# A change to a kernel

A Trainium2 kernel in raw Bass. Each change is traced through the code before it is run; then its result is given, and at the end why.

## The inputs

From the reference program:

~~~python
D_MODEL = 1024
BATCH = 1
SEQ = 512
DEPTH = 2
CONV_DIM = 512
CONV_WIDTH = 3
RET_HEADS = 4
RET_HEAD_DIM = 128
RET_DIM = RET_HEADS * RET_HEAD_DIM
GLA_HEADS = 4
GLA_KEY_HEAD_DIM = 64
GLA_VAL_HEAD_DIM = 128
GLA_KEY_DIM = GLA_HEADS * GLA_KEY_HEAD_DIM
GLA_VAL_DIM = GLA_HEADS * GLA_VAL_HEAD_DIM
GLA_GATE_RANK = 16
GLA_GATE_TAU = 16.0
N_BRANCHES = 3
CHUNK = 64
D_FF = (((8 * D_MODEL + 2) // 3 + 255) // 256) * 256
ROPE_BASE = 10000.0
EPS = 1e-6
IN_COLS = 3 * CONV_DIM + 4 * RET_DIM + 2 * GLA_KEY_DIM + 2 * GLA_VAL_DIM + GLA_GATE_RANK + N_BRANCHES * D_MODEL
DEPTH_2 = 1
HEAD_DIM = 64
D_MIX = D_MODEL
N_HEADS_A = (D_MIX // 2) // HEAD_DIM
N_KV_A = 2
N_HEADS_B = (D_MIX // 2) // HEAD_DIM
DILATED_CONFIGS = ((128, 1), (512, 4), (2048, 16))
Q_BLOCK = 128
GRID_W = 64
ROPE_THETA = 10000.0
D_FF_2 = 2816
NEG_INF = -1e30
A_Q = N_HEADS_A * HEAD_DIM
A_KV = N_KV_A * HEAD_DIM
B_QKV = N_HEADS_B * HEAD_DIM
QKV_COLS = A_Q + 2 * A_KV + 3 * B_QKV
def setup_inputs(seed=0):
    out = dict(first_inputs(seed))
    for name, value in second_inputs(seed + 1).items():
        if name != "x":
            out[name + "_2"] = value
    return out
def setup_inputs(seed=0):
    import zlib
    import numpy as np
    out = dict(_drawn_inputs(seed))
    spreads = {}
    factors = {'ffn1_pre_g_2': 7.795,
     'ffn1_post_g_2': 8.0,
     'mix_pre_g_2': 4.294,
     'mix_post_g_2': 21.3,
     'q_norm_g_2': 8.0,
     'k_norm_g_2': 8.0,
     'ffn2_pre_g_2': 36.863,
     'ffn2_post_g_2': 51.389}
    for name, (base, spread) in spreads.items():
        noise = np.random.default_rng([zlib.crc32(name.encode()), seed]).standard_normal(out[name].shape)
        drawn = base * np.exp(spread * noise) if base else spread * noise
        out[name] = __import__('jax').numpy.asarray(drawn.astype(out[name].dtype))
    for name, factor in factors.items():
        out[name] = (out[name] * factor).astype(out[name].dtype)
    return out
~~~

## The kernel

This version passes the check below. Parts that the changes do not touch are left out, as marked.

~~~python
import math
from contextlib import ExitStack
import numpy as np
import concourse.bass as bass
from concourse import mybir
F32 = mybir.dt.float32
F32R = mybir.dt.float32r
I32 = mybir.dt.int32
U32 = mybir.dt.uint32
ACT = mybir.ActivationFunctionType
ALU = mybir.AluOpType
AX = mybir.AxisListType
CONSTS = 16 * 4
EXP_LN = "natural_log_exp_and_others"
P = 128
T = 512
TT = T // P
D = 1024
# ... lines 19 to 26 left out
NEG = -1e30
# ... lines 28 to 35 left out
RING = 4
RAW = 2
AHEAD = RING - 1
# ... lines 39 to 48 left out
N_QKV = 18
# ... lines 50 to 78 left out
class Outs:
    def __init__(self, quads, s=0):
        self.quads, self.s = quads, s
    def bank(self, e):
        return (self.s + e) % 4
# ... lines 84 to 88 left out
    def __init__(self, sem, per, credit=0):
        self.sem, self.per, self.credit = sem, per, credit
    def upto(self, inst, n):
        return inst * self.per + (self.credit + n)
# ... lines 93 to 120 left out
def build(nc, dram):
    ctx = ExitStack()
    with ctx:
        top = [(nc.sbuf_base + 127) // 128 * 128]
        def place(name, shape, dt=F32, offset=None):
            size = 4 * math.prod(shape[1:])
            if offset is None:
                offset = top[0]
                top[0] += (size + 31) // 32 * 32
                assert top[0] <= nc.sbuf_usable_end, name
            return nc.alloc_sbuf_tensor_at(name, shape, dt, offset=offset)
        x = place("x", [P, KD, T])
        u_hi_at = top[0]
        u_hi = place("u_hi", [P, KD, T], F32R)
        u_lo = place("u_lo", [P, KD, T], F32R)
# ... lines 136 to 155 left out
        wait_cell = place("wait_cell", [P, 2 * len(UNITS)])
        scratch_at = top[0]
        S = [place(f"scratch{i}", [P, T]) for i in range(5)]
        arena = top[0]
        KB = 1024
        place("arena", [P, 88 * KB // 4])
        def region(name, shape, kb, dt=F32):
            assert kb * KB + 4 * math.prod(shape[1:]) <= 88 * KB, name
            return place(name, shape, dt, arena + int(kb * KB))
        sq_x = region("sq_x", [P, KD, T], 0)
        mix_out = region("mix_out", [P, KD, T], 0)
        ffn_out = place("ffn_out", [P, KD, T], F32, u_hi_at)
# ... lines 168 to 172 left out
        g_v = region("g_v", [P, TT, GVAL], 36)
# ... lines 174 to 192 left out
        r_v = region("r_v", [P, TT, RET], 80)
# ... lines 194 to 198 left out
        yb_lo = region("yb_lo", [P, 4, T], 40, F32R)
        mg_hi = region("mg_hi", [P, KD, T], 48, F32R)
        mg_lo = region("mg_lo", [P, KD, T], 64, F32R)
        hid_hi = region("hid_hi", [P, FT, T], 0, F32R)
        hid_lo = region("hid_lo", [P, FT, T], 44, F32R)
# ... lines 204 to 209 stand in the diff
        bias = region("bias", [P, TT, T], 36)
        rope_tab = region("rope_tab", [P, 4, T], 44)
        heads = region("heads", [P, TT, D], 52)
        prob = region("prob", [P, 3, T], 68)
        prob_t = region("prob_t", [P, 2, T], 74)
# ... lines 215 to 226 left out
        ps = [ctx.enter_context(nc.psum_tensor(f"bank{b}", [P, T], F32)) for b in range(8)]
        def sem(name):
            return ctx.enter_context(nc.semaphore(name))
        consts_in = sem("consts_in")
        gains_in = sem("gains_in")
        positions_in = sem("positions_in")
        x_in = [sem(f"x_in{i}") for i in range(X_PARTS)]
        stored = sem("stored")
# ... lines 235 to 240 stand in the diff
        block_done = sem("block_done")
        drained = [sem(f"drained{b}") for b in range(8)]
        filled = [sem(f"filled{b}") for b in range(8)]
        def ev(name, per, credit=0):
            return Event(sem(name), per, credit)
# ... lines 246 to 284 left out
        mg_hi_ev = ev("mg_hi_done", KD)
        mg_lo_ev = ev("mg_lo_done", KD)
        silu_f = ev("silu_f", FT)
        act_f = ev("act_f", FT)
        hid_hi_ev = ev("hid_hi_done", FT)
# ... lines 290 to 295 stand in the diff
        ang_step = sem("ang_step")
        trig_done = sem("trig_done")
        trig_tab = sem("trig_tab")
        side_table, side_per = side_banks()
        def side(key, li=None):
            b, n = side_table[key]
            return Use(ps[b], drained[b], filled[b], n if li is None else li * side_per[b] + n)
        def layer_outs(li):
            return Outs(li * (OUT_LAYER // 4))
        def result(ou, e):
            b = ou.bank(e)
            return Use(ps[b], drained[b], None, ou.uses(e))
        def one(i):
            return slice(i, i + 1) if isinstance(i, int) else bass.ds(i, 1)
# ... lines 310 to 315 left out
        def pe_block(pe, bl, p, ou, e, in_hi, in_lo, k0=0, kn=KD, first=True, last=True, each_k=None):
            b, s = ou.bank(e), bl.slot(p)
            pe.wait_ge(lo_split, bl.n(p) + (RAW + 1))
            if first:
                pe.wait_ge(drained[b], ou.uses(e) + 1)
            for k in range(kn):
                if each_k is not None:
                    each_k(k)
                w = slice(k * P, (k + 1) * P)
                mm = three(ps[b][:, :], w_hi[:, s, w], w_lo[:, s, w], in_hi[:, k0 + k, :], in_lo[:, k0 + k, :],
                           first and k == 0, last and k == kn - 1)
            mm.then_inc(block_done, 1)
        def pe_pair(pe, bl, p, ou, e, in_hi, in_lo, in_ready, inst):
            for i in range(2):
                pe.wait_ge(lo_split, bl.n(p + i) + (RAW + 1))
                pe.wait_ge(drained[ou.bank(e + i)], ou.uses(e + i) + 1)
            for k in range(KD):
                pe.wait_ge(in_ready.sem, in_ready.upto(inst, k + 1))
                w = slice(k * P, (k + 1) * P)
                for i in range(2):
                    s = bl.slot(p + i)
                    mm = three(ps[ou.bank(e + i)][:, :], w_hi[:, s, w], w_lo[:, s, w], in_hi[:, k, :], in_lo[:, k, :],
# ... lines 338 to 340 left out
        def pe_values(pe, bl, p, ou, e):
            for q in range(4):
                s = bl.slot(p + q)
                pe.wait_ge(lo_split, bl.n(p + q) + (RAW + 1))
                for k2 in range(2):
                    k = 2 * q + k2
                    w = slice(k2 * T, (k2 + 1) * T)
                    for t in range(TT):
                        if k == 0:
                            pe.wait_ge(drained[ou.bank(e + t)], ou.uses(e + t) + 1)
                        tok = slice(t * P, (t + 1) * P)
# ... lines 352 to 377 left out
        def act_split(act, bl, p):
            act.wait_ge(raw_in[bl.raw(p)], bl.raw_uses(p) * 16 + 16)
            act.wait_ge(block_done, bl.n(p) + 1)
            nc.scalar.activation(w_hi[:, bl.slot(p), :], raw[:, bl.raw(p), :], ACT.Copy).then_inc(hi_split, 1)
        def dve_split(dve, bl, p):
            dve.wait_ge(hi_split, bl.n(p) + 1)
            nc.vector.tensor_tensor(w_lo[:, bl.slot(p), :], raw[:, bl.raw(p), :],
                                    w_hi[:, bl.slot(p), :].bitcast(F32), ALU.subtract).then_inc(lo_split, 1)
        def act_pre(act, s, gains, tiles=range(KD)):
            for k in tiles:
                act.wait_ge(x_ready.sem, x_ready.upto(s, k + 1))
                nc.scalar.activation(u_hi[:, k, :], x[:, k, :], ACT.Copy, scale=gains[:, k:k + 1]).then_inc(u_hi_ev.sem, 1)
                nc.scalar.activation(sq_x[:, k, :], x[:, k, :], ACT.Square).then_inc(sq_done.sem, 1)
        def act_rsqrt(act, key, li=None, half=False):
# ... lines 392 to 394 left out
            nc.scalar.activation(r[:, :], use.mem[:, :], ACT.Ln, scale=four / D, bias=four * EPS).then_inc(use.drained, 1)
# ... lines 396 to 398 left out
        def act_rsqrt_tm(act, key, li=None):
            use = side(key, li)
            act.wait_ge(use.filled, use.n + 1)
            nc.scalar.activation(r_tm[:, :], use.mem[:, 0:2 * TT:2], ACT.Ln, scale=1.0 / D, bias=EPS).then_inc(use.drained, 1)
# ... lines 403 to 405 left out
        def dve_low(dve, s, gains, k):
            dve.wait_ge(u_hi_ev.sem, u_hi_ev.upto(s, k + 1))
            nc.vector.scalar_tensor_tensor(u_lo[:, k, :], x[:, k, :], gains[:, k:k + 1],
                                           u_hi[:, k, :].bitcast(F32), ALU.mult, ALU.subtract).then_inc(u_lo_ev.sem, 1)
# ... lines 410 to 416 left out
        def act_out(act, s, m, bl, p, ou, e):
# ... lines 418 to 420 left out
            nc.scalar.activation(sq_m[m % 2][:, :], ps[ou.bank(e)][:, :], ACT.Square).then_inc(out_sq.sem, 1)
# ... lines 422 to 431 left out
        def dve_between(dve, s, ou, e, out, next_gains=None):
# ... lines 433 to 452 left out
        def pe_ffn(pe, s, f, bl, ou, pre, post, li=None):
# ... lines 454 to 473 left out
        def act_ffn(act, s, f, bl, ou, pre, post, li=None, half=False, next_gains=None):
            def up(j):
                b, o = turn(bl, ou, j, N_UP, N_UP)
                for i in range(2):
# ... lines 478 to 481 left out
                    act.wait_ge(drained[o.bank(2 * i)], o.uses(2 * i) + 2)
# ... lines 483 to 487 left out
                    nc.scalar.activation(hid_hi[:, one(j * 2 + i), :], flat(f_a[i]), ACT.Copy).then_inc(hid_hi_ev.sem, 1)
# ... lines 489 to 501 left out
        def dve_ffn(dve, s, f, bl, ou, post_gains, next_gains=None):
            def up(j):
                b, o = turn(bl, ou, j, N_UP, N_UP)
                for i in range(2):
                    dve_split(dve, b, 2 * i + AHEAD)
                    if isinstance(j, int) and i == 0:
                        dve_split(dve, b, 1 + AHEAD)
# ... lines 509 to 512 left out
                    if not isinstance(j, int) or i > 0:
                        dve_split(dve, b, 2 * i + 1 + AHEAD)
# ... lines 515 to 518 left out
                    dve.wait_ge(drained[o.bank(2 * i + 1)], o.uses(2 * i + 1) + 2)
                    nc.vector.tensor_tensor(f_a[i][:, :], f_a[i][:, :], r[:, :], ALU.mult).then_inc(act_f.sem, 1)
                    dve.wait_ge(hid_hi_ev.sem, hid_hi_ev.upto(f, j * 2 + (i + 1)))
                    nc.vector.tensor_tensor(hid_lo[:, one(j * 2 + i), :], flat(f_a[i]),
                                            hid_hi[:, one(j * 2 + i), :].bitcast(F32), ALU.subtract).then_inc(hid_lo_ev.sem, 1)
# ... lines 524 to 527 left out
            for m in range(KD):
                for q in range(3):
                    if next_gains is not None or 3 * m + q + AHEAD < 3 * KD:
                        dve_split(dve, b1, 3 * m + q + AHEAD)
# ... lines 532 to 545 left out
        def head_rows(h):
            return slice(HD * (h % 2), HD * (h % 2) + HD)
        def tok(i, n=1):
            return slice(i * P, (i + n) * P)
        def rope_tile(i):
# ... lines 551 to 556 stand in the diff
        block = ctx.enter_context(nc.Block())
        @block.sync
        def _(sp):
            sp.dma_start(pos_i[:, :], dram["positions"].to_broadcast([P, T])).then_inc(positions_in, 16)
            sp.dma_start(inv_freq[:, :], dram["inv_freq"]).then_inc(positions_in, 16)
            sp.dma_start(par2[:, :], dram["par2"]).then_inc(gains_in, 16)
            for i in range(X_PARTS):
                part = slice(i * KD // X_PARTS, (i + 1) * KD // X_PARTS)
                sp.dma_start(x[:, part, :], dram["x"][:, part, :]).then_inc(x_in[i], 16)
            def load(bl, p, col, size):
                if isinstance(col, int):
                    src = dram["weights"][:, col:col + size]
                else:
                    src = dram["weights"][:, bass.ds(sp.snap(col), size)]
                sp.wait_ge(lo_split, bl.n(p) + 1)
                sp.dma_start(raw[:, bl.raw(p), 0:size], src).then_inc(raw_in[bl.raw(p)], 16)
            def ffn(bl, col):
                with sp.Fori(0, UP_TURNS) as j:
# ... lines 575 to 577 left out
                with sp.Fori(0, DOWN_TURNS) as j:
# ... lines 579 to 583 left out
            with sp.Fori(0, LAYERS) as li:
                bl, col = Blocks(li * (N_LAYER // 4)), li * COLS_LAYER
                for i in range(N_HEAD):
                    load(bl, i, col + i * BLK, BLK)
                    if i == RV + 3:
                        src = side("out3", li)
                        sp.wait_ge(src.drained, src.n + 2)
                        sp.dma_start(ret_mask[:, :, :], dram["ret_mask"]).then_inc(masks_in, 16)
                with sp.Fori(0, GATE_TURNS) as j:
# ... lines 593 to 601 left out
                ffn(b.on(KD), col + (c + KD * BLK))
            bl, col = Blocks(LAYERS * (N_LAYER // 4)), LAYERS * COLS_LAYER
            ffn(bl, col)
            bl, col = bl.on(N_FFN), col + COLS_FFN
            for i in range(N_QKV + KD):
# ... lines 607 to 614 stand in the diff
                    sp.wait_ge(x_last, LAST_DVE.index(k) + 1)
                else:
                    sp.wait_ge(x_ready.sem, x_ready.upto(7, k + 1 - sum(v < k for v in LAST_DVE)))
                sp.dma_start(dram["out"][:, k, :], x[:, k, :]).then_inc(stored, 16)
            sp.wait_ge(stored, 16 * KD)
        @block.gpsimd
        def _(pool):
            credits = [(lo_split, RAW), (block_done, RING)] + [(d, 1) for d in drained]
# ... lines 623 to 628 left out
            with pool.Fori(0, LAYERS) as li:
# ... lines 630 to 634 left out
                for i in range(8):
                    to = (r_q if i < 4 else r_k)[:, i % 4, :]
# ... lines 637 to 639 left out
                    pool.wait_ge(drained[ou.bank(RQ + i)], ou.uses(RQ + i) + 2)
                    nc.gpsimd.tensor_tensor(to, rot_in[:, i % 2, :], ret_cos[:, :], ALU.mult).then_inc(rot_c.sem, 1)
                    pool.wait_ge(rot_z.sem, rot_z.upto(li, i + 1))
                    pool.wait_ge(rot_c.sem, rot_c.upto(li, i + 1))
                    nc.gpsimd.tensor_tensor(to, to, rot_s[:, i % 2, :], ALU.add).then_inc(rot_y.sem, 1)
                pool_post(pool, li * 2, mix_out)
# ... lines 646 to 652 stand in the diff
                    pool.wait_ge(q_n.sem, q_n.upto(0, i + 1))
                else:
                    pool.wait_ge(drained[ou.bank(e)], ou.uses(e) + 2)
                nc.gpsimd.tensor_tensor(to, q_in[:, i % 3, :], rope_tab[:, tab, :], ALU.mult).then_inc(rope_c.sem, 1)
                src = side(f"rope{i}")
                pool.wait_ge(src.drained, src.n + 2)
                pool.wait_ge(rope_c.sem, rope_c.upto(0, i + 1))
                nc.gpsimd.tensor_tensor(to, to, q_s[:, i % 2, :], ALU.add).then_inc(rope_y.sem, 1)
# ... lines 661 to 663 left out
        def _(pe):
            def unit(u, li):
                lev, t = UNITS[u]
                if lev == 1:
                    for e in range(4):
                        pe.wait_ge(drained[layer_outs(li).bank(GQ + e)], layer_outs(li).uses(GQ + e) + 2)
# ... lines 670 to 673 left out
                for i, key in enumerate(level_keys(u)):
                    use = side(key, li)
                    pe.wait_ge(use.drained, use.n + 1)
                    if lev == 1:
                        for kt in range(TT):
                            mm = nc.tensor.matmul(use.mem[:, tok(kt)], k[head_rows(i), tok(kt)], q[head_rows(i), tok(kt)],
                                                  start=True, stop=True)
                    else:
                        tiles = [i] if lev == 512 else [0, 2] if lev == 256 else range(TT)
                        n = T // 2 // len(tiles)
                        for c, kt in enumerate(tiles):
                            cols = slice(c * n, (c + 1) * n)
                            mm = nc.tensor.matmul(by_head(use.mem)[:, :, cols], k[:, tok(kt)], by_head(q)[:, :, cols],
                                                  start=True, stop=True)
                    mm.then_inc(use.filled, 1)
            def gla_out(h, li):
                if h % 2 == 0:
                    for t in range(TT):
                        pe.wait_ge(drained[layer_outs(li).bank(GV + t)], layer_outs(li).uses(GV + t) + 2)
# ... lines 693 to 697 left out
                def add(kt, qt, n, s, first=False, last=False):
                    return nc.tensor.matmul(use.mem[:, tok(qt, n)], g_v[:, kt, tok(h)], s, start=first, stop=last)
                for i in range(TT):
# ... lines 701 to 705 left out
            def ret_scores(h, li):
# ... lines 707 to 709 left out
                nc.tensor.matmul(use.mem[:, :], r_k[:, h, tok(0)], r_q[:, h, :], start=True, stop=True).then_inc(use.filled, 1)
# ... lines 711 to 713 left out
                nc.tensor.matmul(use.mem[:, 384:512], r_k[:, h, tok(3)], r_q[:, h, tok(3)], start=True, stop=True).then_inc(use.filled, 1)
                use = side(f"s{h}2", li)
                pe.wait_ge(use.drained, use.n + 1)
                nc.tensor.matmul(use.mem[:, 0:256], r_k[:, h, tok(2)], r_q[:, h, tok(2, 2)], start=True, stop=True).then_inc(use.filled, 1)
# ... lines 718 to 734 left out
            def layer(li):
# ... lines 736 to 755 left out
                for t in range(2):
                    use = side(f"z{t}", li)
                    pe.wait_ge(use.drained, use.n + 1)
                    nc.tensor.matmul(use.mem[:, :], wa2[:, tok(t)], ga_t[:, :], start=True, stop=True).then_inc(use.filled, 1)
# ... lines 760 to 805 left out
            for _ in range(5):
                nc.tensor.matmul(ps[7][:, :], x[:, 0, 0:P], x[:, 0, :], start=True, stop=True)
# ... lines 808 to 817 left out
            def rope(i):
                _, e, _, rot = rope_tile(i)
                if i < 5:
                    pe.wait_ge(q_n.sem, q_n.upto(0, i + 1))
                else:
                    pe.wait_ge(drained[ou.bank(e)], ou.uses(e) + 2)
# ... lines 824 to 826 left out
            pe_pair(pe, bl, 0, ou, 0, u_hi, u_lo, u_lo_ev, 5)
            for i in range(2, 14):
                if i == 5:
                    b, s = ou.bank(5), bl.slot(5)
                    pe.wait_ge(lo_split, bl.n(5) + (RAW + 1))
                    pe.wait_ge(drained[b], ou.uses(5) + 1)
                    for t in range(TT):
                        for k in range(KD):
                            mm = three(ps[b][:, tok(t)], u_hi[:, k, tok(t)], u_lo[:, k, tok(t)],
                                       w_hi[:, s, tok(k)], w_lo[:, s, tok(k)], k == 0, k == KD - 1)
                    mm.then_inc(block_done, 1)
                else:
                    pe_block(pe, bl, i, ou, i, u_hi, u_lo)
# ... lines 840 to 845 left out
                    rope(i - 4)
            rope(10)
            rope(11)
            pe_values(pe, bl, 14, ou, 14)
            rope(12)
# ... lines 851 to 864 stand in the diff
                pe.wait_ge(use.drained, use.n + 1)
                for j in range(TT):
                    mm = nc.tensor.transpose(use.mem[:, tok(j)], prob[:, u % 3, tok(j)], ident_c)
                mm.then_inc(use.filled, 1)
            def weigh(u):
                dense, t, h, it, _ = attention_unit(u)
                if u == 0:
                    pe.wait_ge(drained[ou.bank(5)], ou.uses(5) + 2)
                if u == 32:
                    for i in range(TT):
                        pe.wait_ge(drained[ou.bank(14 + i)], ou.uses(14 + i) + 2)
# ... lines 876 to 879 left out
                v, c = (a_v, HD * h) if dense else (d_v, HD * (2 * t + h))
                for j in range(TT):
                    mm = nc.tensor.matmul(use.mem[:, 0:HD], prob_t[:, u % 2, tok(j)], v[:, j, c:c + HD], start=j == 0, stop=j == TT - 1)
# ... lines 883 to 891 left out
            for k in range(KD):
                e = N_QKV + 64 + k
# ... lines 894 to 898 left out
                pe.wait_ge(drained[ou.bank(e)], ou.uses(e) + 1)
                for t in range(TT):
                    mm = nc.tensor.transpose(ps[ou.bank(e)][:, tok(t)], heads[:, t, tok(k)], ident_c)
                mm.then_inc(turned.sem, 1)
            def heads_k(k):
                pe.wait_ge(drained[ou.bank(N_QKV + 64 + k)], ou.uses(N_QKV + 64 + k) + 2)
            for i in range(KD):
                pe_block(pe, bl, N_QKV + i, ou, N_QKV + 64 + KD + i, u_hi, u_lo, each_k=heads_k if i == 0 else None)
            pe_sums_post(pe, "post3", 5)
            pe_ffn(pe, 6, 3, bl.on(N_QKV + KD), ou.on(N_QKV + 64 + 2 * KD), "pre4", "post4")
        @block.scalar
        def _(act):
            def head_copy(n, li):
# ... lines 912 to 916 left out
                nc.scalar.activation(y, use.mem[:, :], ACT.Copy).then_inc(use.drained, 1)
# ... lines 918 to 920 left out
            def head_rsqrt(n, li):
# ... lines 922 to 925 left out
                nc.scalar.activation(hn_r[:, n % 2, :], use.mem[:, :], ACT.Ln, scale=1.0 / P, bias=EPS).then_inc(use.drained, 1)
# ... lines 927 to 932 left out
            def take_off(u, li):
                lev, t = UNITS[u]
                for i, key in enumerate(level_keys(u)):
# ... lines 936 to 938 left out
                    nc.scalar.activation(s_off[:, 2 * t:2 * t + 2, a:a + T // 2], by_head(use.mem), ACT.Copy).then_inc(use.drained, 1)
            def values(bl, p, ou, e, to):
                for t in range(TT):
                    use = result(ou, e + t)
                    act.wait_ge(block_done, bl.n(p + 3) + (RING + 1))
                    nc.scalar.activation(to[:, t, :], use.mem[:, :], ACT.Copy, scale=r_tm[:, t:t + 1]).then_inc(use.drained, 1)
            def gate_silu(g, ou, li):
                act.wait_ge(drained[ou.bank(GR + g)], ou.uses(GR + g) + 2)
                nc.scalar.activation(tgate[g % 2][:, :], tgate[g % 2][:, :], ACT.Silu).then_inc(silu_g.sem, 1)
            def y_high(n, li):
                if n < 4:
                    act.wait_ge(conv_y.sem, conv_y.upto(li, n + 1))
                    to, of = ya_hi, c_a[:, :]
                else:
                    act.wait_ge(y_gated.sem, y_gated.upto(li, n - 3))
                    to, of = (yc_hi, y_c[:, n % 4, :]) if n < 8 else (yb_hi, y_b[:, n % 4, :])
                nc.scalar.activation(to[:, n % 4, :], of, ACT.Copy).then_inc(y_hi.sem, 1)
            def rotate(i, ou, li):
                act.wait_ge(drained[ou.bank(RQ + i)], ou.uses(RQ + i) + 2)
                if i >= 2:
                    act.wait_ge(rot_y.sem, rot_y.upto(li, i - 1))
                for to, of in ((0, HALF), (HALF, 0)):
                    act.dma_start(rot_s[to:to + HALF, i % 2, :], rot_in[of:of + HALF, i % 2, :]).then_inc(rot_moved[i % 2], 16)
            def layer(li):
# ... lines 963 to 968 left out
                nc.scalar.activation(ga_w[:, :, 0:RANK], par[:, P_WGA:].rearrange("p (k n) -> p k n", k=KD),
                                     ACT.Copy).then_inc(ga_split.sem, 1)
# ... lines 971 to 981 left out
                for t in range(2):
                    act.wait_ge(z_exp.sem, z_exp.upto(li, t + 1))
                    nc.scalar.activation(z_a[t][:, :], z_a[t][:, :], ACT.Ln, bias=1.0).then_inc(z_ln.sem, 1)
# ... lines 985 to 1031 left out
                with act.Fori(0, GATE_TURNS) as j:
                    b, o = turn(bl.on(N_HEAD), ou.on(N_HEAD), j, N_GATE, N_GATE)
                    for i in range(N_GATE // 2):
                        act_split(act, b, 2 * i + AHEAD)
                        act.wait_ge(drained[o.bank(2 * i)], o.uses(2 * i) + 2)
                        nc.scalar.activation(gt[i % 2][:, :], gt[i % 2][:, :], ACT.Sigmoid).then_inc(sig.sem, 1)
                        act_split(act, b, 2 * i + 1 + AHEAD)
                        if i % 3 == 2:
# ... lines 1040 to 1042 left out
                            nc.scalar.activation(mg_hi[:, one(j * 2 + m), :], flat(mac[m]), ACT.Copy).then_inc(mg_hi_ev.sem, 1)
# ... lines 1044 to 1055 left out
            for to, name in ((par_all[:, :, :], "par_all"),
                             (sq_consts[:, :, :], "sq_consts"), (wa2_all[:, :, :], "wa2"), (gla_masks[:, :, :], "gla_masks")):
                act.dma_start(to, dram[name]).then_inc(consts_in, 16)
# ... lines 1059 to 1062 left out
            for i, to in ((0, ret_sin), (1, ret_cos)):
                act.wait_ge(trig_done, i + 1)
                nc.scalar.activation(to[:, :], ang[2 + i][:, :], ACT.Sin).then_inc(trig_tab, 1)
# ... lines 1066 to 1070 left out
            def q_square(i):
                act.wait_ge(drained[ou.bank(i)], ou.uses(i) + 2)
                nc.scalar.activation(sq_h[i % 2][:, :], q_in[:, i % 3, :], ACT.Square).then_inc(q_sq.sem, 1)
            def q_rsqrt(i):
# ... lines 1075 to 1079 left out
                nc.scalar.activation(q_r[:, :], use.mem[:, :], ACT.Ln, scale=n / HD, bias=n * EPS).then_inc(use.drained, 1)
# ... lines 1081 to 1083 left out
            for i in range(18):
                if i != 1:
                    act_split(act, bl, i + AHEAD)
                if i == 0:
                    act_split(act, bl, 1 + AHEAD)
# ... lines 1089 to 1092 left out
                if i == 5:
                    act.wait_ge(r_tm_done.sem, r_tm_done.upto(LAYERS, 1))
                    use = result(ou, 5)
                    act.wait_ge(block_done, bl.n(5) + (RING + 1))
                    for t in range(TT):
                        last = nc.scalar.activation(a_v[:, t, :], use.mem[:, tok(t)], ACT.Copy, scale=r_tm[:, t:t + 1])
# ... lines 1099 to 1106 stand in the diff
                    if u >= 3:
                        old = side(f"pt{u - 3}")
                        act.wait_ge(old.filled, old.n + 1)
                    if u >= 4:
                        act.wait_ge(inv_done.sem, inv_done.upto(0, u - 3))
                    b = ou.bank(e)
                    nc.scalar.activation(prob[:, u % 3, :], ps[b][:, :], ACT.Exp, bias=row_max[:, u % 4:u % 4 + 1],
                                         accum_out=row_sum[:, u % 4:u % 4 + 1]).then_inc(drained[b], 1)
                if u >= 33:
# ... lines 1116 to 1120 left out
                    nc.scalar.activation(prob_t[:, v % 2, :], use.mem[:, :], ACT.Copy).then_inc(use.drained, 1)
            for k in range(KD):
                act.wait_ge(turned.sem, turned.upto(0, k + 1))
                nc.scalar.activation(u_hi[:, k, :], ps[ou.bank(N_QKV + 64 + k)][:, :], ACT.Copy).then_inc(hd_hi.sem, 1)
            for m in range(KD):
                act_split(act, bl, N_QKV + m + AHEAD)
                act_out(act, 5, m, bl, N_QKV + m, ou, N_QKV + 64 + KD + m)
            act_rsqrt(act, "post3")
            act_pre(act, 6, par2[:, H_F2PRE:H_F2PRE + KD])
            act_ffn(act, 6, 3, bl.on(N_QKV + KD), ou.on(N_QKV + 64 + 2 * KD), "pre4", "post4", half=True)
        @block.vector
        def _(dve):
            def exponents(u, li):
# ... lines 1134 to 1141 left out
                nc.vector.tensor_tensor(er, cr, mid, ALU.subtract)
                nc.vector.tensor_tensor(el, mid, cl, ALU.subtract).then_inc(lev_d.sem, 1)
            def decayed(u, li):
# ... lines 1145 to 1151 left out
                for h in range(2):
                    to = by_head(lev_q[:, u % 2, :])[head_rows(h), h, :].rearrange("p (n b) -> p n b", b=lev // 2)
                    nc.vector.tensor_tensor(to, halves(g_q[:, t, :], lev)[1][head_rows(h)], er[head_rows(h)], ALU.mult)
                nc.vector.tensor_tensor(halves(lev_k[:, u % 2, :], lev)[0], halves(g_k[:, t, :], lev)[0], el, ALU.mult).then_inc(lev_qk.sem, 1)
            def select(u, li):
# ... lines 1157 to 1164 left out
                elif lev in MASKED:
# ... lines 1166 to 1170 left out
                    for h in range(2):
                        to = s_diag[:, 2 * t + h, :].rearrange("p (a n b) -> p a n b", a=TT, b=lev)[:, :, :, b:]
                        of = by_head(use.mem)[:, h, :].rearrange("p (a n b) -> p a n b", a=TT, b=b)
                        copy = nc.vector.copy_predicated(to, mask.bitcast(U32), of)
                    copy.then_inc(use.drained, 1)
            def y_low(n, li):
                dve.wait_ge(y_hi.sem, y_hi.upto(li, n + 1))
                hi, lo, of = ((ya_hi, ya_lo, c_a[:, :]), (yc_hi, yc_lo, y_c[:, n % 4, :]), (yb_hi, yb_lo, y_b[:, n % 4, :]))[n // 4]
                nc.vector.tensor_tensor(lo[:, n % 4, :], of, hi[:, n % 4, :].bitcast(F32), ALU.subtract).then_inc(y_lo.sem, 1)
            def conv(i, bl, ou, li):
# ... lines 1181 to 1183 left out
                if part == 0:
                    nc.vector.tensor_tensor(c_t[:, :], use.mem[:, :], r[:, :], ALU.mult).then_inc(use.drained, 1)
                    dve.wait_ge(drained[ou.bank(CV + i)], ou.uses(CV + i) + 2)
                    nc.vector.tensor_tensor(c_t[:, :], c_t[:, :], r[:, :], ALU.mult).then_inc(conv_t.sem, 1)
                elif part == 1:
                    dve.wait_ge(conv_t.sem, conv_t.upto(li, c + 1))
                    nc.vector.tensor_tensor(c_z[:, 2:], use.mem[:, :], c_t[:, :], ALU.mult).then_inc(use.drained, 1)
                    dve.wait_ge(drained[ou.bank(CV + i)], ou.uses(CV + i) + 2)
# ... lines 1192 to 1200 left out
                else:
                    nc.vector.tensor_tensor(c_b[:, :], use.mem[:, :], r[:, :], ALU.mult).then_inc(use.drained, 1)
                    dve.wait_ge(drained[ou.bank(CV + i)], ou.uses(CV + i) + 2)
# ... lines 1204 to 1241 left out
            def layer(li):
# ... lines 1243 to 1249 left out
                nc.vector.tensor_tensor(ga_w[:, :, RANK:2 * RANK], par[:, P_WGA:].rearrange("p (k n) -> p k n", k=KD),
                                        ga_w[:, :, 0:RANK].bitcast(F32), ALU.subtract).then_inc(ga_split.sem, 1)
# ... lines 1252 to 1279 left out
                for t in range(2):
                    dve.wait_ge(z_ln.sem, z_ln.upto(li, t + 1))
                    nc.vector.scalar_tensor_tensor(z_b[:, t, :], z_b[:, t, :], 0.0, z_a[t][:, :], ALU.min, ALU.subtract).then_inc(z_log.sem, 1)
# ... lines 1283 to 1319 left out
                for t in range(TT):
                    dve.wait_ge(drained[ou.bank(RV + t)], ou.uses(RV + t) + 2)
# ... lines 1322 to 1355 left out
                with dve.Fori(0, GATE_TURNS) as j:
                    b, o = turn(bl.on(N_HEAD), ou.on(N_HEAD), j, N_GATE, N_GATE)
                    for i in range(N_GATE // 2):
# ... lines 1359 to 1367 left out
                        to = mac[m] if branch == 0 else br
                        nc.vector.tensor_tensor(to[:, :], use.mem[:, :], gt[i % 2][:, :], ALU.mult).then_inc(use.drained, 1)
                        if branch > 0:
                            dve.wait_ge(drained[o.bank(2 * i + 1)], o.uses(2 * i + 1) + 2)
# ... lines 1372 to 1374 left out
                        if branch == 2:
                            dve.wait_ge(mg_hi_ev.sem, mg_hi_ev.upto(li, j * 2 + (m + 1)))
                            nc.vector.tensor_tensor(mg_lo[:, one(j * 2 + m), :], flat(mac[m]),
                                                    mg_hi[:, one(j * 2 + m), :].bitcast(F32), ALU.subtract).then_inc(mg_lo_ev.sem, 1)
# ... lines 1379 to 1398 left out
            def within_turn(i, shift):
                to = ang[2 + i]
                step(nc.vector.tensor_scalar(ang[1][:, :], ang[0][:, :], 1 / (2 * math.pi), shift, ALU.mult, ALU.add))
                step(nc.vector.tensor_scalar(ang[1][:, :], ang[1][:, :], magic, magic, ALU.add, ALU.subtract))
                for n, part in enumerate(two_pi):
                    of = ang[0] if n == 0 else to
                    step(nc.vector.scalar_tensor_tensor(to[:, :], ang[1][:, :], -part, of[:, :], ALU.mult, ALU.add))
                step(nc.vector.tensor_scalar(to[:, :], to[:, :], shift * 2 * math.pi, 3.1415925, ALU.add, ALU.min))
                nc.vector.tensor_scalar(to[:, :], to[:, :], -3.1415925, None, ALU.max).then_inc(trig_done, 1)
# ... lines 1408 to 1430 left out
                                               ALU.mult, ALU.mult).then_inc(q_n.sem, 1)
            def roped(i):
                _, _, tab, _ = rope_tile(i)
                use = side(f"rope{i}")
                dve.wait_ge(use.filled, use.n + 1)
# ... lines 1436 to 1442 stand in the diff
                    dve_split(dve, bl, i + AHEAD)
                if i == 0:
                    dve_split(dve, bl, 1 + AHEAD)
                    dve.wait_ge(r_done.sem, r_done.upto(5, 1))
                tile = i if i < 5 else i - 1
                if i != 5 and i < 14:
# ... lines 1449 to 1452 left out
                    to = q_in[:, tile % 3, :]
                    if 6 <= i < 10:
                        nc.vector.scalar_tensor_tensor(to, use.mem[:, :], HD ** -0.5, r[:, :], ALU.mult, ALU.mult).then_inc(use.drained, 1)
                    else:
                        nc.vector.tensor_tensor(to, use.mem[:, :], r[:, :], ALU.mult).then_inc(use.drained, 1)
                if 1 <= i <= 5:
# ... lines 1459 to 1464 stand in the diff
                scores = ps[ou.bank(N_QKV + u)]
                dve.wait_ge(scored.sem, scored.upto(0, u + 1))
                if not dense:
                    nc.vector.tensor_tensor(scores[:, :], scores[:, :], bias[:, it, :], ALU.add).then_inc(biased.sem, 1)
# ... lines 1469 to 1474 stand in the diff
                if 0 <= v < 64:
                    dve.wait_ge(drained[ou.bank(N_QKV + v)], ou.uses(N_QKV + v) + 2)
                    nc.vector.reciprocal(row_inv[:, v % 4:v % 4 + 1], row_sum[:, v % 4:v % 4 + 1]).then_inc(inv_done.sem, 1)
                if 0 <= v < 32:
                    use = side(f"pt{v}")
# ... lines 1480 to 1485 left out
                if v >= 0:
                    _, _, _, it, col = attention_unit(v)
# ... lines 1488 to 1490 left out
                    nc.vector.tensor_scalar(heads[:, it, col:col + HD], use.mem[:, 0:HD], row_inv[:, v % 4:v % 4 + 1], None,
                                            ALU.mult).then_inc(use.drained, 1)
            for k in range(KD):
                b = ou.bank(N_QKV + 64 + k)
                dve.wait_ge(hd_hi.sem, hd_hi.upto(0, k + 1))
                nc.vector.tensor_tensor(u_lo[:, k, :], ps[b][:, :], u_hi[:, k, :].bitcast(F32), ALU.subtract).then_inc(drained[b], 1)
            for m in range(KD):
                e = N_QKV + 64 + KD + m
                dve_split(dve, bl, N_QKV + m + AHEAD)
                dve_out(dve, 5, m, ou, e, par2[:, H_MPOST:H_MPOST + KD], mix_out)
            dve_between(dve, 5, ou, N_QKV + 64 + 2 * KD - 1, mix_out, par2[:, H_F2PRE:H_F2PRE + KD])
            dve_ffn(dve, 6, 3, bl.on(N_QKV + KD), ou.on(N_QKV + 64 + 2 * KD), par2[:, H_F2POST:H_F2POST + KD])
# ... lines 1503 to 1564 left out
def constants():
# ... lines 1566 to 1586 left out
    bias = np.where(times > 0, np.log(np.maximum(times, 1)), NEG).astype(f)
# ... lines 1588 to 1592 left out
def kernel(**inputs):
# ... lines 1594 to 1607 left out
    dram = {k: nc.dram_tensor(f"in_{k}", v.shape, mybir.dt.from_np(v.dtype), kind="ExternalInput").ap() for k, v in arrays.items()}
    dram["out"] = nc.dram_tensor("out", (P, KD, T), F32, kind="ExternalOutput").ap()
# ... lines 1610 to 1613 left out
~~~

## The check

Each version is built for the chip and then run in the instruction-level simulator with its race detector on. The run must end, and the outputs must be finite and agree with the reference within bounds. A version can fail by a data race, a semaphore race, a deadlock, NaN or inf, wrong values, a read of memory that it has not written, or a refusal by the build. The simulator fills memory that was never written with NaN and refuses most reads of bytes that still belong to an earlier tile.

## Change 1, to the kernel above

~~~diff
--- before.py
+++ after.py
@@ -204,6 +204,12 @@
         a_q = region("a_q", [P, 4, T], 0)
         a_k = region("a_k", [P, 1, T], 8)
         a_v = region("a_v", [P, TT, P], 10)
+        a_q_lo, a_k_lo = region("a_q_lo", [P, 4, T], 0, F32R), region("a_k_lo", [P, 1, T], 8, F32R)
+        d_q_lo, d_k_lo = region("d_q_lo", [P, 4, T], 12, F32R), region("d_k_lo", [P, 4, T], 20, F32R)
+        a_q_st = [region("a_q_st0", [P, 4, T], 36, F32R), region("a_q_st1", [P, TT, D], 52, F32R)[:, :, T:]]
+        a_k_st = [place(f"a_k_st{h}", [P, 1, T], F32R, scratch_at + h * 4 * T) for h in range(2)]
+        d_q_st = [u_hi[:, 4 * h:4 * h + 4, :] for h in range(2)]
+        d_k_st = [u_lo[:, 4 * h:4 * h + 4, :] for h in range(2)]
         d_q = region("d_q", [P, 4, T], 12)
         d_k = region("d_k", [P, 4, T], 20)
         d_v = region("d_v", [P, TT, T], 28)
@@ -235,6 +241,9 @@
         x_last = sem("x_last")
         masks_in = sem("masks_in")
         tables_in = sem("tables_in")
+        bias_in = sem("bias_in")
+        dense_stacked = sem("dense_stacked")
+        dilated_stacked = sem("dilated_stacked")
         raw_in = [sem(f"raw_in{i}") for i in range(RAW)]
         hi_split = sem("hi_split")
         lo_split = sem("lo_split")
@@ -290,6 +299,7 @@
         hid_lo_ev = ev("hid_lo_done", FT)
         q_sq, q_rr, q_n = ev("q_sq", 5), ev("q_rr", 5), ev("q_n", 5)
         rope_c, rope_y = ev("rope_c", 13), ev("rope_y", 13)
+        qk_hi, qk_lo = ev("qk_hi", 18), ev("qk_lo", 18)
         biased, maxed = ev("biased", 32), ev("maxed", 64)
         scored, inv_done = ev("scored", 64), ev("inv_done", 64)
         turned, hd_hi = ev("turned", KD), ev("hd_hi", KD)
@@ -551,6 +561,15 @@
             if i < 5:
                 return (a_q[:, i, :] if i < 4 else a_k[:, 0, :]), i, 0, C_ROT16
             return (d_q if i < 9 else d_k)[:, (i - 5) % 4, :], i + 1, 2, C_ROT32
+        def dense_tile(j):
+            if j < 4:
+                return a_q[:, j, :], a_q_lo[:, j, :], [st[:, j, :] for st in a_q_st]
+            return a_k[:, 0, :], a_k_lo[:, 0, :], [st[:, 0, :] for st in a_k_st]
+        def dilated_part(j):
+            h, pair = j % 2, slice(j // 2 % 2 * 2, j // 2 % 2 * 2 + 2)
+            of, lo, st = (d_q, d_q_lo, d_q_st) if j < 4 else (d_k, d_k_lo, d_k_st)
+            rows = head_rows(h)
+            return of[rows, pair, :], lo[rows, pair, :], st[h][rows, pair, :]
         def attention_unit(u):
             dense, t, h, it = u < 32, u % 32 // 8, u // 4 % 2, u % 4
             return dense, t, h, it, HD * (t + 4 * h if dense else 8 + 2 * t + h)
@@ -607,8 +626,22 @@
                 load(bl, i, col + i * BLK, BLK)
                 if i == RING:
                     sp.wait_ge(r_done.sem, r_done.upto(4, 2))
-                    sp.dma_start(bias[:, :, :], dram["bias"]).then_inc(tables_in, 16)
                     sp.dma_start(rope_tab[:, :, :], dram["rope_tab"]).then_inc(tables_in, 16)
+                if 12 <= i < 17:
+                    j = i - 12
+                    _, lo, st = dense_tile(j)
+                    sp.wait_ge(qk_lo.sem, 2 * j + 2)
+                    for h in range(2):
+                        rows, other = head_rows(h), head_rows(1 - h)
+                        sp.dma_start(st[h][other], lo[rows] if j < 4 else st[h][rows]).then_inc(dense_stacked, 16)
+                if i == N_QKV + AHEAD + RAW - 1:
+                    sp.wait_ge(qk_lo.sem, 18)
+                    for h in range(2):
+                        rows, other = head_rows(h), head_rows(1 - h)
+                        sp.dma_start(d_q_st[h][other], d_q_lo[rows, :, :]).then_inc(dilated_stacked, 16)
+                        sp.dma_start(d_k_st[h][other], d_k_st[h][rows]).then_inc(dilated_stacked, 16)
+                    sp.wait_ge(scored.sem, 32)
+                    sp.dma_start(bias[:, :, :], dram["bias"]).then_inc(bias_in, 16)
             ffn(bl.on(N_QKV + KD), col + (N_QKV + KD) * BLK)
             for k in range(KD):
                 if k in LAST_DVE:
@@ -646,7 +679,7 @@
                 pool_post(pool, li * 2 + 1, ffn_out)
             pool_post(pool, 4, ffn_out)
             ou = Outs(LAYERS * (OUT_LAYER // 4), OUT_FFN)
-            pool.wait_ge(tables_in, 32)
+            pool.wait_ge(tables_in, 16)
             for i in range(13):
                 to, e, tab, _ = rope_tile(i)
                 if i < 5:
@@ -851,14 +884,20 @@
             def score(u):
                 dense, t, h, it, _ = attention_unit(u)
                 if u == 0:
-                    pe.wait_ge(rope_y.sem, rope_y.upto(0, 5))
+                    pe.wait_ge(qk_lo.sem, 10)
+                    pe.wait_ge(dense_stacked, 160)
                 if u == 32:
-                    pe.wait_ge(rope_y.sem, rope_y.upto(0, 13))
+                    pe.wait_ge(qk_lo.sem, 18)
+                    pe.wait_ge(dilated_stacked, 64)
                 e = N_QKV + u
                 pe.wait_ge(drained[ou.bank(e)], ou.uses(e) + 1)
-                q, k = (a_q, a_k[:, 0, :]) if dense else (d_q, d_k[:, t, :])
-                nc.tensor.matmul(ps[ou.bank(e)][:, :], q[head_rows(h), t, tok(it)], k[head_rows(h), :],
-                                 start=True, stop=True).then_inc(scored.sem, 1)
+                to, rows = ps[ou.bank(e)][:, :], head_rows(h)
+                if dense:
+                    q, k, k_lo = a_q_st[h], a_k_st[h][:, 0, :], a_k_lo[rows, 0, :]
+                else:
+                    q, k, k_lo = d_q_st[h], d_k_st[h][:, t, :], d_k_lo[rows, t, :]
+                nc.tensor.matmul(to, q[:, t, tok(it)], k, start=True, stop=False)
+                nc.tensor.matmul(to, q[rows, t, tok(it)], k_lo, start=False, stop=True).then_inc(scored.sem, 1)
             def turn_probs(u):
                 pe.wait_ge(drained[ou.bank(N_QKV + u)], ou.uses(N_QKV + u) + 2)
                 use = side(f"pt{u}")
@@ -1099,8 +1138,18 @@
                     last.then_inc(use.drained, 1)
                 if 1 <= i <= 5:
                     q_rsqrt(i - 1)
+                if 6 <= i < 11:
+                    of, _, st = dense_tile(i - 6)
+                    act.wait_ge(rope_y.sem, i - 5)
+                    for h in range(2):
+                        rows = head_rows(h)
+                        nc.scalar.activation(st[h][rows], of[rows], ACT.Copy).then_inc(qk_hi.sem, 1)
             values(bl, 14, ou, 14, d_v)
             for u in range(65):
+                if 2 <= u < 18 and u % 2 == 0:
+                    of, _, st = dilated_part(u // 2 - 1)
+                    act.wait_ge(rope_y.sem, 13)
+                    nc.scalar.activation(st, of, ACT.Copy).then_inc(qk_hi.sem, 1)
                 if u < 64:
                     e = N_QKV + u
                     act.wait_ge(maxed.sem, maxed.upto(0, u + 1))
@@ -1436,7 +1485,7 @@
                 if i >= 2:
                     dve.wait_ge(rope_y.sem, rope_y.upto(0, i - 1))
                 if i == 0:
-                    dve.wait_ge(tables_in, 32)
+                    dve.wait_ge(tables_in, 16)
                 nc.vector.tensor_tensor(q_s[:, i % 2, :], use.mem[:, :], rope_tab[:, tab + 1, :], ALU.mult).then_inc(use.drained, 1)
             for i in range(18):
                 if i != 1:
@@ -1459,6 +1508,13 @@
                     q_norm(i - 1)
                 if 2 <= i < 14:
                     roped(i - 2)
+                if 7 <= i < 12:
+                    j = i - 7
+                    of, lo, st = dense_tile(j)
+                    dve.wait_ge(qk_hi.sem, 2 * j + 2)
+                    for h in range(2):
+                        rows = head_rows(h)
+                        nc.vector.tensor_tensor(lo[rows], of[rows], st[h][rows].bitcast(F32), ALU.subtract).then_inc(qk_lo.sem, 1)
             roped(12)
             def row_maximum(u):
                 dense, t, h, it, _ = attention_unit(u)
@@ -1469,6 +1525,12 @@
                     dve.wait_ge(biased.sem, biased.upto(0, u - 31))
                 nc.vector.tensor_reduce(row_max[:, u % 4:u % 4 + 1], scores[:, :], AX.X, ALU.max, negate=True).then_inc(maxed.sem, 1)
             for u in range(67):
+                if 4 <= u < 20 and u % 2 == 0:
+                    of, lo, st = dilated_part(u // 2 - 2)
+                    dve.wait_ge(qk_hi.sem, 10 + u // 2 - 1)
+                    nc.vector.tensor_tensor(lo, of, st.bitcast(F32), ALU.subtract).then_inc(qk_lo.sem, 1)
+                if u == 32:
+                    dve.wait_ge(bias_in, 16)
                 if u < 64:
                     row_maximum(u)
                 v = u - 2
~~~

### Trace

1. Hunks in the diff's order.
 - Regions: `a_q_lo`, `a_k_lo`, `d_q_lo`, `d_k_lo` are F32R views over `a_q` (0 KB), `a_k` (8), `d_q` (12), `d_k` (20). `a_q_st` takes 36–44 KB and columns 512–1023 of the 52–68 KB block. `a_k_st` takes scratch tiles 0 and 1. `d_q_st` and `d_k_st` are halves of `u_hi` and `u_lo`.
 - Semaphores `bias_in`, `dense_stacked`, `dilated_stacked`; events `qk_hi`, `qk_lo` (18 each); helpers `dense_tile` and `dilated_part`.
 - SP: the bias load moves later, and stacking DMAs are added at i = 12..16 and i = 22.
 - Pool and DVE: `tables_in` waits go from 32 to 16.
 - PE `score`: new waits, and two accumulating matmuls replace one.
 - ACT: copies into the stacks, at i = 6..10 and u = 2..16.
 - DVE: low parts at i = 7..11 and u = 4..18, plus a `bias_in` wait at u = 32.

2. Places and extents. `a_q_st0` is 4·512·4 = 8 KB, so 36–44, exactly the bytes of `bias`. `a_q_st1` is cut from [P, 4, 1024] at 52 KB, the same layout as `heads`, keeping columns 512 and up. `attention_unit` puts dense heads at HD·(t+4h), at most column 511, and dilated ones from 512. Dense results therefore do not touch the stack. A dilated `heads` write starts at v = 32 and waits for a PE result issued after the dense scores. Nothing passes 88 KB.

3. Counts. ACT makes 5·2 = 10 `qk_hi` increments in the dense part and 8 in the dilated part (u = 2, 4, ..., 16), 18 in all. DVE waits 2j+2 = 2..10, then 10 + u//2 − 1 = 11 at u = 4 and 18 at u = 18. `qk_lo` also ends at 18. `dense_stacked` gets 5·2·16 = 160 and `dilated_stacked` gets 2·2·16 = 64, which match the PE waits. `tables_in` now has one 16.

4. Can the new waits form a cycle? ACT at i = 6 waits for `rope_y` 1, which needs DVE's `roped(0)` at i = 2 and PE's first rope. The printed `rope(i - 4)` puts that after block 4, and ACT split block 4 at i = 0. At i = 10, `rope_y` 5 needs `roped(4)` at DVE i = 6, after PE block 8, split by ACT at i = 5. DVE at i = 7 first splits block 10 (ACT i = 7, after `rope_y` 1), then waits for ACT's copy from i = 6. SP after load 12 waits for `qk_lo` 2, from DVE i = 7, which needs only load 10. After load 16 it waits for 10, from DVE i = 11, which needs load 14. No cycle in these lines; the conditions at 840–844 are left out.

5. The late SP point is i = 18+3+2−1 = 22. Load 22 needs block 20 split, which DVE does at i = 17; load 23 would need block 21, split only after attention. The wait `qk_lo` ≥ 18 is met by DVE at u = 18, in the dense units. `scored` ≥ 32 then frees 36–44 KB for `bias`, and DVE at u = 32 waits for `bias_in`. The PE can issue score 31 without either, so this order is live too.

6. Could ACT overwrite `u_hi` while the PE still reads it for QKV? `values(bl, 14, ...)` waits `bl.n(p + 3) + (RING + 1)` on `block_done`, so the last QKV matmuls are complete before u = 2. The later `hd_hi` copies into `u_hi` wait on `turned`, after every score on the PE.

7. In-place low parts: `lo[rows]` and `of[rows]` are the same bytes, element for element, and ACT's read of `of` is finished by the `qk_hi` wait. Both SBUF inputs start at partition 0 or both at 64, hence in one quadrant.

8. Arithmetic: `a_q_st[h]` holds q_hi in rows h and q_lo in the other rows; `a_k_st[h]` holds k_hi in both. The K = 128 matmul gives q_hi·k_hi + q_lo·k_hi, and the K = 64 one adds q_hi·k_lo. Flags start True/False and stop False/True form one group in one bank. The intended value is sound.

9. `a_k_st` over scratch tiles 0 and 1: whether a live tile of this phase (`q_in`, `q_s`, `r`) sits there is decided at left-out lines 215–226 and 136–155, so this stays open.

10. Are the stacking DMAs legal for their queue? The lines are `sp.dma_start(st[h][other], lo[rows] if j < 4 else st[h][rows])`, `sp.dma_start(d_q_st[h][other], d_q_lo[rows, :, :])` and `sp.dma_start(d_k_st[h][other], d_k_st[h][rows])`. SP is a HWDGE queue. Every destination is F32R: `a_q_st` and `a_k_st` by declaration, `d_q_st` and `d_k_st` through `u_hi` and `u_lo`. No `bitcast(F32)` appears on either side. Sources are F32R as well, so at first sight the dtypes agree and nothing is cast.

11. That reading of step 10 does not hold. The Trainium skill's DMA page (Bandwidth & Descriptors) says a float32r source is read as float32, so a float32r destination always counts as a cast. It also says casting is possible only on the GpSimd software queue, enforced at build time. All 14 new SP stacking transfers (10 dense, 4 dilated) are thus casts on a HWDGE queue.

12. Does the unchanged code show such a transfer accepted? SP's printed loads go to `x`, `raw`, `pos_i`, `par2`, `bias` and `rope_tab`; `x`, `bias` and `rope_tab` are declared without F32R. `w_hi` and `u_hi` are filled by ACT, and `w_lo` and `u_lo` by DVE. `raw` feeds an ACT copy to F32R, which suggests plain F32. No printed DMA in the old code writes a declared F32R tile.

13. Weighing: synchronisation, counts and arithmetic close on the printed lines, with the scratch alias open. The float32r destination on SP is met when the instruction is built, ahead of any simulated access and on every schedule. The forecast is a refusal by the build at the first dense stacking DMA.

Verdict before the run: the build refuses it (chance of passing: 7 in 100).

### Result

The version was refused by the build.

~~~text
ValueError: only gpsimd can initiate dmas that cast (dtypes that differ, or float32r to float32r), but attempted to cast in_=AP(tensor=SBTensorHandle(name='a_q_lo_121', shape=VecI64([128, 4, 512]), dtype=dt.float32r, base_partition=0, manual_sbuf_range=(135296, 143488), manual_base_name='a_q_lo', donated_from=None), offset=0, ap=[[2048, 64], [1, 512]], const_val=None, runtime_checks=(), dep_tracking_offset=None) to out=AP(tensor=SBTensorHandle(name='a_q_st0_125', shape=VecI64([128, 4, 512]), dtype=dt.float32r, base_partition=0, manual_sbuf_range=(172160, 180352), manual_base_name='a_q_st0', donated_from=None), offset=131072, ap=[[2048, 64], [1, 512]], const_val=None, runtime_checks=(), dep_tracking_offset=None)
  line 1672, in kernel: build(nc, dram)
  line 577, in build: @block.sync
  line 636, in _: sp.dma_start(st[h][other], lo[rows] if j < 4 else st[h][rows]).then_inc(dense_stacked, 16)
~~~

## Trying a fix

Step 11 found this. The message names its first transfer, `a_q_lo` to `a_q_st0`, both float32r, at line 636 in `@block.sync`. The repair must issue all 14 stacking transfers from the Pool queue, keeping their waits and the rounded F32R operands.

~~~diff
--- before.py
+++ after.py
@@ -628,17 +628,5 @@
                     sp.wait_ge(r_done.sem, r_done.upto(4, 2))
                     sp.dma_start(rope_tab[:, :, :], dram["rope_tab"]).then_inc(tables_in, 16)
-                if 12 <= i < 17:
-                    j = i - 12
-                    _, lo, st = dense_tile(j)
-                    sp.wait_ge(qk_lo.sem, 2 * j + 2)
-                    for h in range(2):
-                        rows, other = head_rows(h), head_rows(1 - h)
-                        sp.dma_start(st[h][other], lo[rows] if j < 4 else st[h][rows]).then_inc(dense_stacked, 16)
                 if i == N_QKV + AHEAD + RAW - 1:
-                    sp.wait_ge(qk_lo.sem, 18)
-                    for h in range(2):
-                        rows, other = head_rows(h), head_rows(1 - h)
-                        sp.dma_start(d_q_st[h][other], d_q_lo[rows, :, :]).then_inc(dilated_stacked, 16)
-                        sp.dma_start(d_k_st[h][other], d_k_st[h][rows]).then_inc(dilated_stacked, 16)
                     sp.wait_ge(scored.sem, 32)
                     sp.dma_start(bias[:, :, :], dram["bias"]).then_inc(bias_in, 16)
@@ -692,4 +680,15 @@
                 pool.wait_ge(rope_c.sem, rope_c.upto(0, i + 1))
                 nc.gpsimd.tensor_tensor(to, to, q_s[:, i % 2, :], ALU.add).then_inc(rope_y.sem, 1)
+            for j in range(5):
+                _, lo, st = dense_tile(j)
+                pool.wait_ge(qk_lo.sem, 2 * j + 2)
+                for h in range(2):
+                    rows, other = head_rows(h), head_rows(1 - h)
+                    pool.dma_start(st[h][other], lo[rows] if j < 4 else st[h][rows]).then_inc(dense_stacked, 16)
+            pool.wait_ge(qk_lo.sem, 18)
+            for h in range(2):
+                rows, other = head_rows(h), head_rows(1 - h)
+                pool.dma_start(d_q_st[h][other], d_q_lo[rows, :, :]).then_inc(dilated_stacked, 16)
+                pool.dma_start(d_k_st[h][other], d_k_st[h][rows]).then_inc(dilated_stacked, 16)
             pool_post(pool, 5, mix_out)
             pool_post(pool, 6, ffn_out, [k for k in range(KD) if k not in LAST_DVE])
~~~

The Pool queue may issue these casts. Totals stay 160 and 64. The dense transfers follow the last rope tile and precede the wait for 18, so the dense scores can start while DVE produces the remaining low parts. SP still holds `bias` until `scored` reaches 32. The scratch alias under `a_k_st`, the left-out Pool lines and numeric bounds remain the risks; a hidden second fault is plausible. Chance of passing: 62 in 100.

The patched version passed the check.

The pass confirms that the Pool queue may issue all 14 float32r stacking transfers, and that counts, orders and values hold in the simulator; nothing ran on a chip. The patch cures the fault for the check. It gives up stacking dense tiles between the QKV blocks. The try's "must issue" from the Pool queue is too strong: by the message's rule, `.bitcast(F32)` on both sides would leave no cast on `sp`.

## Why change 1 failed

The rule that decides comes from the message, and the Trainium skill's DMA page agrees: float32r to float32r counts as a cast, and casting belongs to the software queue that GpSimd issues. Equal declared dtypes do not make a plain copy when both are float32r. The two dilated statements broke the same rule, though the build stopped before reaching them. Before the change no stacking DMA existed: `a_q` and `a_k` are plain F32 and fed the scores directly.

On a chip. The build refuses this version, so no program exists and nothing reaches a chip.

The trace in hindsight. The forecast was right. Step 11 decided it by applying the float32r rule to SP, and step 13 named the "first dense stacking DMA", which is the one refused.

Step 12 has a false list: "SP's printed loads go to `x`, `raw`, `pos_i`, `par2`, `bias` and `rope_tab`". SP also loads `inv_freq` and `ret_mask`. That step's claim that "No printed DMA in the old code writes a declared F32R tile" rests on left-out declarations, such as those of `par_all` and `wa2_all`.

Step 2 on when dilated `heads` writes occur and step 4 on cycles lean partly on left-out lines. The patched version keeps the same places and counts, so its pass settles the `a_k_st` scratch doubt of step 9 for the simulator. It moves the stacking transfers and their `qk_lo` waits from SP to Pool, so its pass does not settle the SP orders of steps 4 and 5 as traced.

To carry over. When a change adds a DMA on the SP or ACT queue, check the dtype of both access patterns: float32r to float32r counts as a cast, as differing dtypes do, and only GpSimd may issue a cast. Issue it from GpSimd, with its waits checked against that queue's order, or, where only bits have to move between SBUF tiles, as here, make it a plain copy by a bitcast of both sides to float32.
